# A change to a kernel

A Trainium2 kernel in Tile. Each change is traced through the code before it is run; then its result is given, and at the end why.

## The inputs

From the reference program:

~~~python
D_MODEL = 1024
BATCH = 1
SEQ = 128
DEPTH = 2
DEC_BATCH = 1
DEC_SEQ = 512
PAST_LEN = 128
GRID_W = 64
EPS = 1e-6
F32 = jnp.float32
A_HEADS = 4
A_DK = 128
A_DV = 128
A_W = A_HEADS * A_DK
CHUNK = 32
LB_FLOOR = 1e-30
NEG_BIG = -1e30
B_W = 512
B_GROUPS = 4
CONV_W = 3
C_HEADS = 8
C_NOPE = 64
C_ROPE = 32
C_V = 64
C_Q_LORA = 384
C_KV_LORA = 256
ROPE_THETA = 10000.0
Q_BLOCK = 128
D_FF = 2816
N_BRANCH = 3
IN_SIZES = (A_W, A_W, A_W, A_W, A_W, B_W, B_W, B_W, C_Q_LORA, C_KV_LORA + C_ROPE, N_BRANCH * D_MODEL)
IN_COLS = 5 * A_W + 3 * B_W + C_Q_LORA + C_KV_LORA + C_ROPE + N_BRANCH * D_MODEL
kernel_name = 'hybrid_flow_backbone_step'
_drawn_inputs = setup_inputs
def setup_inputs(seed: int = 0) -> dict:
    key = jax.random.key(seed)
    ks = jax.random.split(key, 32)
    def nrm(k, shape, scale):
        return jax.random.normal(k, shape, F32) * scale
    def gain(k, shape):
        return 1.0 + 0.05 * jax.random.normal(k, shape, F32)
    return {
        'x_prompt': nrm(ks[0], (BATCH, SEQ, D_MODEL), 1.0),
        'x_sample': nrm(ks[1], (DEC_BATCH, DEC_SEQ, D_MODEL), 1.0),
        'state_hgrn': nrm(ks[2], (DEC_BATCH, DEPTH, 2, A_HEADS, A_DK, A_DV), 0.5),
        'cache_mla': nrm(ks[3], (DEC_BATCH, DEPTH, PAST_LEN, C_KV_LORA + C_ROPE), 1.0),
        'c': nrm(ks[4], (DEC_BATCH, D_MODEL), 1.0),
        'c_ctx': nrm(ks[5], (D_MODEL,), 1.0),
        'w_ada': nrm(ks[6], (DEPTH, D_MODEL, 6 * D_MODEL), 0.3 * D_MODEL ** -0.5),
        'b_ada': nrm(ks[7], (DEPTH, 6 * D_MODEL), 0.01),
        'norm1': gain(ks[8], (DEPTH, D_MODEL)),
        'w_in': nrm(ks[9], (DEPTH, D_MODEL, IN_COLS), D_MODEL ** -0.5),
        'hgrn_lb_logits': nrm(ks[10], (DEPTH, 2, A_W), 0.5),
        'hgrn_gnorm': gain(ks[11], (DEPTH, A_DV)),
        'w_o_hgrn': nrm(ks[12], (DEPTH, A_W, D_MODEL), A_W ** -0.5),
        'conv_w': nrm(ks[13], (DEPTH, CONV_W, B_W), CONV_W ** -0.5),
        'w_o_conv': nrm(ks[14], (DEPTH, B_W, D_MODEL), B_W ** -0.5),
        'mla_q_norm': gain(ks[15], (DEPTH, C_Q_LORA)),
        'w_q_up': nrm(ks[16], (DEPTH, C_Q_LORA, C_HEADS * (C_NOPE + C_ROPE)), C_Q_LORA ** -0.5),
        'mla_kv_norm': gain(ks[17], (DEPTH, C_KV_LORA)),
        'w_kv_up': nrm(ks[18], (DEPTH, C_KV_LORA, C_HEADS * (C_NOPE + C_V)), C_KV_LORA ** -0.5),
        'w_o_mla': nrm(ks[19], (DEPTH, C_HEADS * C_V, D_MODEL), (C_HEADS * C_V) ** -0.5),
        'w_out': nrm(ks[20], (DEPTH, D_MODEL, D_MODEL), D_MODEL ** -0.5),
        'norm2': gain(ks[21], (DEPTH, D_MODEL)),
        'w_up': nrm(ks[22], (DEPTH, D_MODEL, 2 * D_FF), D_MODEL ** -0.5),
        'ffn_conv_w': nrm(ks[23], (DEPTH, CONV_W, 2 * D_FF), CONV_W ** -0.5),
        'w_down': nrm(ks[24], (DEPTH, D_FF, D_MODEL), D_FF ** -0.5),
        'final_norm': gain(ks[25], (D_MODEL,)),
    }
def setup_inputs(seed=0):
    import zlib
    import numpy as np
    out = dict(_drawn_inputs(seed))
    spreads = {}
    factors = {'state_hgrn': 8.0,
     'cache_mla': 8.0,
     'b_ada': 2.829,
     'hgrn_gnorm': 8.0,
     'mla_q_norm': 8.0,
     'w_q_up': 3.192,
     'norm2': 4.452}
    for name, (base, spread) in spreads.items():
        noise = np.random.default_rng([zlib.crc32(name.encode()), seed]).standard_normal(out[name].shape)
        drawn = base * np.exp(spread * noise) if base else spread * noise
        out[name] = __import__('jax').numpy.asarray(drawn.astype(out[name].dtype))
    for name, factor in factors.items():
        out[name] = (out[name] * factor).astype(out[name].dtype)
    return out
~~~

## The kernel

This version passes the check below. Parts that the changes do not touch are left out, as marked.

~~~python
from contextlib import ExitStack
import concourse.bass as bass
import concourse.tile as tile
from concourse import mybir
from concourse._compat import with_exitstack
F32 = mybir.dt.float32
R32 = mybir.dt.float32r
I32 = mybir.dt.int32
U8 = mybir.dt.uint8
AF = mybir.ActivationFunctionType
ALU = mybir.AluOpType
AX = mybir.AxisListType
P = 128
DEPTH = 2
TC, TS = 128, 512
T = TC + TS
TK = T + P
NCH = T // P
D = 1024
KD = D // P
HA = 4
HC = 8
FF = 2816
NFF = FF // P
EPS = 1e-6
HALF = T // 2
SEGS = (((0, TC, 0), (TC, HALF, 1)), ((HALF, T, 1),))
ALLSEGS = ((0, TC, 0), (TC, T, 1))
LO = 512 - HALF
LEVELS = (1, 2, 4, 8, 16, 32, 64)
# ... lines 31 to 35 left out
NG = 70 + 2 * NFF
@with_exitstack
def hybrid_flow_kernel(ctx: ExitStack, tc: tile.TileContext, a: dict):
    nc = tc.nc
    V, S, G, PE = nc.vector, nc.scalar, nc.gpsimd, nc.tensor
    const = ctx.enter_context(tc.tile_pool(name="const", bufs=1))
    wp = ctx.enter_context(tc.tile_pool(name="wp", bufs=4))
    mp = ctx.enter_context(tc.tile_pool(name="mp", bufs=8))
    small = ctx.enter_context(tc.tile_pool(name="small", bufs=4))
    def cload(name, shape, src, dt=F32):
        t = const.tile(list(shape), dt, name=name)
        nc.sync.dma_start(t, src)
        return t
    def pool_of(name, **kw):
        return tc.tile_pool(name=name, bufs=1, reuse_waits="tile", **kw)
    def psum_of(name):
        return pool_of(name, space=bass.MemoryType.PSUM)
    def tmp_t(name):
        return mp.tile([P, T], F32, tag="xa", name=name, bufs=8)
    def strided(t, off, dims):
        b = t[:]
        return bass.AP(b.tensor, b.offset + off, (tuple(b.ap[0]),) + tuple(dims))
    def half(j):
        return slice(j * HALF, (j + 1) * HALF)
# ... lines 60 to 68 stand in the diff
        else:
            pool, n = keep
            hi = pool.tile([P, cols], R32, tag=f"khi{cols}", name="khi", bufs=n)
            lo = pool.tile([P, cols], R32, tag=f"klo{cols}", name="klo", bufs=n)
        split(raw[:, :cols], hi[:, :cols], lo[:, :cols])
        return hi, lo
    def weights(srcs, keep=None):
        W = []
        for src in srcs:
            n = src.shape[-1] // P
            wh, wl = load_w(src, n * P, keep)
            W += [(wh[:, i * P:(i + 1) * P], wl[:, i * P:(i + 1) * P]) for i in range(n)]
# ... lines 81 to 83 left out
    def product(o, W, X, j):
        n = len(W)
        for k, ((wh, wl), (xh, xl)) in enumerate(zip(W, X, strict=True)):
            PE.matmul(o, wh, xh[:, half(j)], start=(k == 0), stop=False)
            PE.matmul(o, wh, xl[:, half(j)], start=False, stop=False)
            PE.matmul(o, wl, xh[:, half(j)], start=False, stop=(k == n - 1))
    def linear(srcs, X, evict):
        W = weights(srcs)
        for j in range(2):
            o = ps.lin()
# ... lines 94 to 111 stand in the diff
        V.tensor_scalar(out.bitcast(I32), sh, -1, 0x5F3759DF, ALU.mult, ALU.add)
        t = small.tile([P, n], F32, tag="rs_t", name="rs_t")
        for _ in range(3):
            V.tensor_tensor(t, out, out, ALU.mult)
            V.scalar_tensor_tensor(t, t, -0.5, m, ALU.mult, ALU.mult)
            V.scalar_tensor_tensor(out, t, 1.5, out, ALU.add, ALU.mult)
    def rstd_bc(sqs, n, tmp, t0, t1):
        starts = [min(c, t1 - P) for c in range(t0, t1, P)]
        nw = len(starts)
        sums = ps.one()
        for c, s0 in enumerate(starts):
            for i, s in enumerate(sqs):
                PE.matmul(sums[:, 2 * c:2 * c + 2], s[:, s0:s0 + P], ones[:, 0:2],
                          start=(i == 0), stop=(i == len(sqs) - 1))
        m = small.tile([P, NCH], F32, tag="rs_m", name="rs_m")
        V.tensor_scalar(m[:, :nw], sums[:, 0:2 * nw:2], 1.0 / n, EPS, ALU.mult, ALU.add)
        r = small.tile([P, NCH], F32, tag="rs_r", name="rs_r")
        rsqrt_small(r[:, :nw], m[:, :nw], nw)
# ... lines 130 to 213 stand in the diff
    def run(steps, n=None):
        for _ in steps:
            if n is not None:
                n -= 1
                if n <= 0:
                    return
    def ada_scale(l, which):
        sc = modT[l][:, 8 + 24 * which:16 + 24 * which, :]
        V.scalar_tensor_tensor(amul[l][:, which], sc, 1.0,
                               norms[:, l, which].unsqueeze(2).to_broadcast([P, KD, 2]), ALU.add, ALU.mult)
    class Squares:
# ... lines 225 to 228 left out
        def add(self, i, j):
            c = half(j)
            n = self.count[j]
            self.count[j] += 1
            if n < 2:
                S.activation(self.acc[n][:, c], x[i][:, c], AF.Square)
            else:
                s = self.pool.tile([P, HALF], F32, tag="sq", name="sq", bufs=2)
                S.activation(s, x[i][:, c], AF.Square)
                (G if n < KD - 2 else V).tensor_tensor(self.acc[n % 2][:, c], self.acc[n % 2][:, c], s, ALU.add)
        def rstd(self, j):
            dg = self.pool.tile([P, 3 * P], F32, tag="dg", name="dg", bufs=1)
            return rstd_bc(self.acc, D, dg, j * HALF, (j + 1) * HALF)
# ... lines 242 to 248 stand in the diff
            xh, xl = X[i]
            on_pool = i % 2 == 1
            for s0, s1, s in SEGS[j]:
                b0, b1 = s0 - j * HALF, s1 - j * HALF
                sh = modT[l][:, 24 * which + i, s:s + 1]
                V.scalar_tensor_tensor(t[:, b0:b1], x[i][:, s0:s1], amul[l][:, which, i, s:s + 1],
                                       bc[:, b0:b1], ALU.mult, ALU.mult)
                if on_pool:
                    S.activation(t[:, b0:b1], t[:, b0:b1], AF.Identity, bias=sh)
                else:
                    S.activation(xh[:, s0:s1], t[:, b0:b1], AF.Identity, bias=sh)
                    V.scalar_tensor_tensor(xl[:, s0:s1], t[:, b0:b1], sh, xh[:, s0:s1].bitcast(F32),
                                           ALU.add, ALU.subtract)
            if on_pool:
# ... lines 263 to 276 stand in the diff
        F = t640("F", 1, (P, 2, T))
        QK = t640("QK", 2, (P, 4, T))
        vT = t640("vT")
        gs = t640("gs", 2)
        def sig(o, scale=1.0):
            s = hp.tile([P, HALF], F32, tag="sg", name="sg", bufs=3)
            S.activation(s, o, AF.Sigmoid, scale=scale)
            return s
        def query(o, j, c):
            V.scalar_tensor_tensor(q[:, c], o, QSCALE, sig(o), ALU.mult, ALU.mult)
        def forget(d):
            i = d * HA + h
            def ev(o, j, c):
                s1, s2 = sig(o), sig(o, -1.0)
                S.activation(F[:, d, c], s1, AF.Identity, scale=om[:, l, i:i + 1], bias=lbm[:, l, i:i + 1])
                S.activation(QK[:, 2 + d, c], s2, AF.Identity, scale=om[:, l, i:i + 1], bias=lbd[:, l, i:i + 1])
            return ev
        def gate(o, j, c):
            V.scalar_tensor_tensor(gs[:, c], o, gnorm[:, l:l + 1], sig(o), ALU.mult, ALU.mult)
# ... lines 296 to 301 stand in the diff
    def hgrn_scan(l, h, proj, hp, st, y):
        def t640(tag, bufs=1):
            return hp.tile([P, T], F32, tag=tag, name=tag, bufs=bufs)
        q, F, QK, vT, gs = proj
        ksum = t640("kc", 2)
        G.tensor_tensor(ksum, QK[:, 2], QK[:, 3], ALU.add)
        A = t640("A")
        A3 = A.rearrange("p (c t) -> p c t", c=NCH)
        def put(level, o):
            V.copy_predicated(A3, masks[:, level].unsqueeze(1).to_broadcast([P, NCH, P]),
                              o[:, 0:T].rearrange("p (c t) -> p c t", c=NCH))
        Tot = F
        for li, hh in enumerate(LEVELS):
            nb = P // (2 * hh)
            kc = t640("kc", 2)
            S.copy(kc.rearrange("p (b two h) -> p b two h", two=2, h=hh),
                   strided(QK, 2 * T, ((2 * hh, nb * NCH), (T + hh, 2), (1, hh))))
            o = ps.two("sc")
            for c in range(NCH):
                PE.matmul(o[:, c * P:(c + 1) * P], kc[:, c * P:(c + 1) * P],
# ... lines 322 to 325 left out
            V.tensor_tensor(up, up, strided(Tot, 0, ((n, 2), (2, nblk), (0, hh))), ALU.mult)
            dn = strided(QK, 0, dims)
            V.tensor_tensor(dn, dn, strided(Tot, n + 1, ((-n, 2), (2, nblk), (0, hh))), ALU.mult)
            T2 = hp.tile([P, 2, nblk], F32, tag=f"T{hh}", name=f"T{hh}", bufs=1)
            V.tensor_tensor(T2, Tot[:, :, 0:n:2], Tot[:, :, 1:n:2], ALU.mult)
            Tot = T2
            if li == 0:
                S.copy(A, o[:, 0:T])
                o = ps.two("sc")
                for c in range(NCH):
                    PE.matmul(o[:, c * P:(c + 1) * P], ksum[:, c * P:(c + 1) * P], q[:, c * P:(c + 1) * P],
                              start=True, stop=True)
# ... lines 338 to 344 stand in the diff
        S.copy(Vt, o[:, 0:T])
        Sd = [[None] * NCH for _ in range(2)]
        for d in range(2):
            chunks = (0, 1, 2, 3) if d == 0 else (0, 4, 3, 2)
            pt = ps.one()
            for i, c in enumerate(chunks):
                PE.transpose(pt[:, i * P:(i + 1) * P], QK[:, 2 + d, c * P:(c + 1) * P], ident)
            kt = hp.tile([P, 4, P], F32, tag="kc", name="kt", bufs=2)
            S.copy(kt, pt.rearrange("p (c t) -> p c t", c=4))
            pu = ps.one()
            for i, c in enumerate(chunks):
                PE.matmul(pu[:, i * P:(i + 1) * P], kt[:, i], Vt[:, c * P:(c + 1) * P], start=True, stop=True)
            ns = hp.tile([P, 4, P], F32, tag=f"S{d}", name=f"S{d}", bufs=1)
            S.copy(ns[:, 0], pu[:, 0:P])
            nc.sync.dma_start(a["new_state"][l, d, h], ns[:, 0])
            prev = st[:, d * HA + h]
            for i, c in enumerate(chunks):
# ... lines 362 to 364 left out
                V.scalar_tensor_tensor(ns[:, i], prev, Tot[:, d, c:c + 1], pu[:, i * P:(i + 1) * P],
                                       ALU.mult, ALU.add)
                prev = ns[:, i]
            Sd[d][4 if d == 0 else 1] = prev
        po = ps.two("sc")
        for c in range(NCH):
            o = po[:, c * P:(c + 1) * P]
            cc = slice(c * P, (c + 1) * P)
            PE.matmul(o, Vt[:, cc], A[:, cc], start=True, stop=(c == 0))
            if c > 0:
                PE.matmul(o, Sd[0][c], QK[:, 1, cc], start=False, stop=False)
                PE.matmul(o, Sd[1][c], QK[:, 0, cc], start=False, stop=True)
        o = po[:, 0:T]
        sq = t640("kc", 2)
        S.activation(sq, o, AF.Square)
        V.tensor_tensor(y, o, gs, ALU.mult)
        bc = rstd_bc([sq], P, t640("og"), 0, T)
        V.tensor_tensor(y, y, bc, ALU.mult)
    PADW = T + 3
    def conv_tile(l, i, X, cp, ch, y):
        hs = tmp_t("hs")
        linear(w_main(l, G_CONV + 3 * i), X, lambda o, j, c: S.copy(hs[:, c], o))
        def mul_h(o, j, c):
            for s0, s1, s in SEGS[j]:
                V.tensor_tensor(ch[:, 1 + s + s0:1 + s + s1], o[:, s0 - j * HALF:s1 - j * HALF],
                                hs[:, s0:s1], ALU.mult)
        linear(w_main(l, G_CONV + 3 * i + 1), X, mul_h)
        n = PADW - 2
        u = y
        V.tensor_scalar(u, ch[:, 0:n], conv_w[:, l, 0, i:i + 1], None, ALU.mult)
        V.scalar_tensor_tensor(u, ch[:, 1:1 + n], conv_w[:, l, 1, i:i + 1], u, ALU.mult, ALU.add)
        V.scalar_tensor_tensor(u, ch[:, 2:2 + n], conv_w[:, l, 2, i:i + 1], u, ALU.mult, ALU.add)
        def mul_b(o, j, c):
            for s0, s1, s in SEGS[j]:
                V.tensor_tensor(y[:, s + s0:s + s1], o[:, s0 - j * HALF:s1 - j * HALF], y[:, s + s0:s + s1],
                                ALU.mult)
        linear(w_main(l, G_CONV + 3 * i + 2), X, mul_b)
    def merge(l, br, m, X, Y, h_acc, pool, first):
        th = pool.tile([P, T], F32, tag="th", name="th", bufs=2)
        linear(w_main(l, G_GATE + br * KD + m), X,
               lambda o, j, c: S.activation(th[:, c], o, AF.Tanh, scale=0.5))
        if first:
            h_acc[m] = tmp_t("h")
        dst = h_acc[m] if first else th
        linear([a["w_o"][l, br, m]], Y,
               lambda o, j, c: V.scalar_tensor_tensor(dst[:, c], th[:, c], 1.0, o, ALU.add, ALU.mult))
        if not first:
            (V if br == 0 and m >= KD - 2 else G).tensor_tensor(h_acc[m], h_acc[m], th, ALU.add)
    def mla_setup(l, X, kp):
# ... lines 414 to 420 left out
        cc = tmp_t("cc")[:, 0:2 * P].rearrange("p (k t) -> p k t", k=2)
# ... lines 422 to 424 left out
        ck = [tmp_t("ck") for _ in range(2)]
        cq = [tmp_t("cq") for _ in range(3)]
        sk, sq = tmp_t("sk"), tmp_t("sq")
# ... lines 428 to 438 left out
        for g, t, s, first in todo[:3]:
# ... lines 440 to 443 left out
        for (g, t, s, first), W in zip(todo[:3], Ws):
# ... lines 445 to 447 left out
        for g, t, s, first in todo[3:]:
            linear(w_main(l, g), X, lambda o, j, c: ev(o, j, c, t, s, first))
        t1 = tmp_t("t1")
        def rope_keys(o, j, c):
            for s0, s1, s in SEGS[j]:
                src = o[:, s0 - j * HALF:s1 - j * HALF]
# ... lines 454 to 463 left out
        bc = rstd_bc([sk], 256, dg, 0, T)
# ... lines 465 to 468 left out
        bc = rstd_bc([sq], 384, dg, 0, T)
# ... lines 470 to 488 left out
    def mla_values(l, hf, kv, kp):
        wh, wl = load_w(a["w_v"][l, hf], 512)
        Vh = kp.tile([P, TK // P, 4, P], R32, tag="Vh", name="Vh")
        for c0 in range(0, TK // P, 2):
# ... lines 493 to 499 left out
            for c in (c0, c0 + 1):
                for par in range(2):
                    src = o[:, (c - c0) * 256:(c - c0 + 1) * 256].rearrange(
# ... lines 503 to 507 left out
    def mla_keys(l, pair, kv, KT):
        wh, wl = load_w(a["w_k"][l, pair], 256)
# ... lines 510 to 520 left out
    def mla_query(l, hd, CQ, rope, kp):
# ... lines 522 to 527 left out
        def ev(o, j, c):
            S.mul(q[:, c], o, ASCALE)
            s0, s1, _ = SEGS[j][-1]
            V.scalar_tensor_tensor(t2[r:r + 32, s0:s1], o[r + 32:r + 64, s0 - j * HALF:s1 - j * HALF], ASCALE,
                                   sinT[r + 32:r + 64, s0 - TC:s1 - TC], ALU.mult, ALU.mult)
        linear([a["w_q"][l, hd]], CQ, ev)
        V.tensor_tensor(q[r:r + 32, TC:T], q[r:r + 32, TC:T], cosT[r:r + 32], ALU.mult)
        V.tensor_tensor(q[r:r + 32, TC:T], q[r:r + 32, TC:T], t2[r:r + 32, TC:T], ALU.add)
        split(q, qh, ql)
        return qh, ql
    def softmax_block(par, Q, KTp, tq, k0, nk):
# ... lines 539 to 541 left out
        o = ps.two("sc")
        hk = nk // 2 if nk > 512 else nk
        for qq, kk, st, sp in ((qh, kh, True, False), (qh, kl, False, False), (ql, kh, False, True)):
            for j in range(nk // hk):
                PE.matmul(o[:, 512 - hk + j * hk:512 + j * hk], qq[rows, tq * P:(tq + 1) * P],
                          kk[rows, k0 + j * hk:k0 + (j + 1) * hk], start=st, stop=sp)
        s = o[:, 512 - hk:512 - hk + nk]
        nmx = small.tile([P, 1], F32, tag="nmx", name="nmx")
        V.tensor_reduce(nmx, s, axis=AX.X, op=ALU.max, negate=True)
        p = tmp_t("p")
        den = small.tile([P, 1], F32, tag="den", name="den")
        S.activation(p[:, 0:nk], s, AF.Exp, bias=nmx, accum_out=den)
        V.reciprocal(den, den)
        S.mul(p[:, 0:nk], p[:, 0:nk], den)
        return p
    def transpose_block(p, nk, pth, ptl, qcol):
        o = ps.two("pt")
        n = nk // P
        for i in range(n):
            PE.transpose(o[:, i * P:(i + 1) * P], p[:, i * P:(i + 1) * P], ident)
        split(o[:, 0:nk].rearrange("p (c t) -> p c t", c=n),
              pth[:, 0:n, qcol:qcol + P], ptl[:, 0:n, qcol:qcol + P])
    def weigh_values(hd, Vh, pth, ptl, nq, kc0, nkc, y, t0, kp):
        par = hd % 2
        po = ps.one()
        for i in range(nkc):
            for x_, st, sp in ((pth, i == 0, False), (ptl, False, i == nkc - 1)):
                PE.matmul(po[:, 0:nq], Vh[:, kc0 + i, hd % 4], x_[:, i, 0:nq], start=st, stop=sp)
        a0, b0 = (0, 64) if par == 0 else (64, 0)
        tmp = kp.tile([P, HALF], F32, tag="pvt", name="pvt")
        S.copy(tmp[a0:a0 + 64, 0:nq], po[b0:b0 + 64, 0:nq])
        V.tensor_tensor(y[a0:a0 + 64, t0:t0 + nq], po[a0:a0 + 64, 0:nq], tmp[a0:a0 + 64, 0:nq], ALU.add)
    def mla_pair(pair, Qs, KT, Vh, kp, y):
# ... lines 575 to 583 left out
        for par in range(2):
            for i in range(NCH):
# ... lines 586 to 589 left out
                if pend is not None:
                    finish(pend)
                pend = (2 * pair + par, i, p, pts)
        finish(pend)
    def up_half(W, X, o, j):
        product(o[:, LO + j * HALF:LO + (j + 1) * HALF], W, X, j)
    def ffn_conv(l, g, o, fp):
        o = o[:, LO:LO + T]
        u = fp.tile([P, T], F32, tag="u", name="u", bufs=4)
        S.mul(u, o, fconv[:, l, 1, g:g + 1])
        for s0, s1, s in ALLSEGS:
            V.scalar_tensor_tensor(u[:, s0 + 1:s1], o[:, s0:s1 - 1], fconv[:, l, 0, g:g + 1], u[:, s0 + 1:s1],
                                   ALU.mult, ALU.add)
            V.scalar_tensor_tensor(u[:, s0:s1 - 1], o[:, s0 + 1:s1], fconv[:, l, 2, g:g + 1], u[:, s0:s1 - 1],
                                   ALU.mult, ALU.add)
        return u
    def ffn_act(ua, ub, fp):
        S.activation(ua, ua, AF.Silu)
        V.tensor_tensor(ua, ua, ub, ALU.mult)
        fh = fp.tile([P, T], R32, tag="fh", name="fh", bufs=7)
# ... lines 610 to 629 stand in the diff
            for i in range(KD):
                nc.scalar.dma_start(a["x_keep"][i], x[i])
        with pool_of("yp") as yp:
            yB = [yp.tile([P, T + 1], F32, tag="yB", name="yB", bufs=4) for _ in range(4)]
            yC = [yp.tile([P, T], F32, tag="yC", name="yC", bufs=4) for _ in range(4)]
            with pool_of("cp") as cp, pool_of("kp") as kp:
                pad = cp.tile([P, PADW], F32, name="pad")
                for c in (0, TC + 1, PADW - 1):
                    G.memset(pad[:, c:c + 1], 0.0)
                CQ, kv, KT, rope = mla_setup(l, X, kp)
                for pair in range(4):
                    if pair % 2 == 0:
                        Vh = mla_values(l, pair // 2, kv, kp)
                    mla_keys(l, pair, kv, KT)
# ... lines 644 to 655 stand in the diff
            with pool_of("zp") as zp:
                def split_y(br, y):
                    Y = []
                    for t in y:
                        yh = zp.tile([P, T], R32, tag="yh", name="yh", bufs=4)
                        yl = zp.tile([P, T], R32, tag="yl", name="yl", bufs=4)
                        for s0, s1, s in ALLSEGS:
                            off = s if br == 1 else 0
# ... lines 664 to 682 stand in the diff
                            next(todo)
                    for _ in todo:
                        pass
# ... lines 686 to 698 stand in the diff
            for j in range(2):
                for m in both_ways(j):
                    if j == 0:
                        W[m] = weights(w_main(l, G_OUT + m), (wo, 2 * KEEP) if m < KEEP else None)
                        nc.scalar.dma_start(new_x(m), a["xT"][m] if l == 0 else a["x_keep"][m])
                    o = ps.lin()
# ... lines 705 to 722 stand in the diff
                groups = [(s * NFF + j, 2 * j + s) for j in range(k0, k1) for s in range(2)]
                us = []
                def done(g, o):
                    us.append(ffn_conv(l, g, o, fp))
                    if len(us) == 2:
                        Y.append(ffn_act(us[0], us[1], fp))
                        us.clear()
                lead = 3 if pi == 0 else 0
                held = []
                for g, wg in groups[:lead]:
                    W = weights(w_main(l, G_UP + wg))
                    o = ps.two("f")
                    up_half(W, X, o, 0)
                    held.append((g, W, o))
                for g, W, o in held:
                    up_half(W, X, o, 1)
                    done(g, o)
                for i, (g, wg) in enumerate(groups[lead:]):
                    W = weights(w_main(l, G_UP + wg))
                    o = ps.two("f")
                    for j in range(2):
                        up_half(W, X, o, j)
                    done(g, o)
                    run(steps, 2)
                if l == 0 and last:
                    run(steps)
                    ada_scale(1, 0)
                    ada_scale(1, 1)
                W = {}
                for j in range(2):
                    for m in both_ways(j) if last else range(KD):
                        if j == 0:
                            srcs = [a["w_down"][l, m][:, k * P:min(k + 4, k1) * P] for k in range(k0, k1, 4)]
                            W[m] = weights(srcs, (fp, KEEP) if last and m < KEEP else None)
                        f = ps.two("f")
                        run(steps, 1)
                        for jj in ((j,) if last else (0, 1)):
                            o = f[:, 512 * jj:512 * jj + HALF]
                            product(o, W[m], Y, jj)
# ... lines 762 to 784 stand in the diff
    f = np.float32
    g = {k: np.asarray(v) for k, v in inp.items()}
    x = np.concatenate([g["x_prompt"][0], g["x_sample"][0]], axis=0)
    out = {"xT": x.T.reshape(KD, P, T)}
    def cols(w, kt):
        n = w.shape[1] // P
        return w.reshape(kt, P, n, P).transpose(2, 1, 0, 3).reshape(n, P, kt * P)
    swap = np.concatenate([np.arange(8, 16), np.arange(0, 8), np.arange(24, 32), np.arange(16, 24)])
    rope = np.arange(32)
    mains, wos, wqs, wks, wvs, wds, adas = [], [], [], [], [], [], []
    for l in range(DEPTH):
        wi = g["w_in"][l]
        ix = []
        for h in range(HA):
            for s in range(5):
                ix.append(np.arange(P) + s * 512 + h * P)
        for i in range(4):
            for s in (7, 6, 5):
                ix.append(np.arange(P) + s * 512 + i * P)
        ix.append(np.arange(384) + 4096)
        ix.append(np.arange(256) + 4480)
        kr = np.concatenate([rope, swap]) + 4736
        ix += [kr, kr]
        ix.append(np.arange(3072) + 4768)
        up = []
        for j in range(NFF):
            up += [np.arange(P) + j * P, np.arange(P) + FF + j * P]
        main = np.concatenate([wi[:, np.concatenate(ix)], g["w_out"][l], g["w_up"][l][:, np.concatenate(up)]], axis=1)
        main = cols(main, KD)
        mains.append(main.reshape(NG, P, 2, 512).transpose(0, 2, 1, 3))
        wos.append(np.stack([cols(g[k][l], 4) for k in ("w_o_hgrn", "w_o_conv", "w_o_mla")]))
# ... lines 816 to 820 left out
        wqs.append(cols(g["w_q_up"][l][:, np.concatenate(qi)], 3))
        kv = g["w_kv_up"][l].reshape(256, HC, P)
        wks.append(cols(kv[:, :, :64].reshape(256, 512), 2))
        v = kv[:, :, 64:].reshape(2, P, 2, 256)
        wvs.append(v.transpose(2, 1, 0, 3).reshape(2, P, 512))
        wds.append(cols(g["w_down"][l], NFF))
        ad = g["w_ada"][l].reshape(KD, P, 12, 512)
        adas.append(ad.transpose(2, 0, 1, 3))
    out.update(w_main=np.stack(mains), w_o=np.stack(wos), w_q=np.stack(wqs), w_k=np.stack(wks), w_v=np.stack(wvs),
               w_down=np.stack(wds), w_ada=np.stack(adas))
    st = g["state_hgrn"][0]
    out["state"] = st.transpose(0, 3, 1, 2, 4).reshape(DEPTH, P, 8, P)
    ca = g["cache_mla"][0]
    out["cache_c"] = ca[:, :, :256].reshape(DEPTH, P, 2, P).transpose(0, 3, 2, 1)
    cr = ca[:, :, 256:].transpose(0, 2, 1)
    out["cache_r"] = np.concatenate([cr, cr, cr, cr], axis=1)
    out["cT"] = np.stack([g["c_ctx"], g["c"][0]], axis=1).reshape(KD, P, 2).transpose(1, 0, 2)
    out["b_ada"] = g["b_ada"].reshape(DEPTH, 48, P).transpose(2, 0, 1)
    out["norms"] = np.stack([g["norm1"], g["norm2"]], axis=1).reshape(DEPTH, 2, KD, P).transpose(3, 0, 1, 2)
    out["fnorm"] = g["final_norm"].reshape(KD, P).T
    out["lbl"] = g["hgrn_lb_logits"].reshape(DEPTH, 8, P).transpose(2, 0, 1)
    out["gnorm"] = g["hgrn_gnorm"].T
    out["conv_w"] = g["conv_w"].reshape(DEPTH, 3, 4, P).transpose(3, 0, 1, 2)
    out["qn_w"] = g["mla_q_norm"].reshape(DEPTH, 3, P).transpose(2, 0, 1)
    out["kn_w"] = g["mla_kv_norm"].reshape(DEPTH, 2, P).transpose(2, 0, 1)
    out["fconv"] = g["ffn_conv_w"].reshape(DEPTH, 3, 2 * NFF, P).transpose(3, 0, 1, 2)
    out["ident"] = np.eye(P, dtype=f)
    out["sel"] = np.array([[1, 0], [0, 1], [1, 0], [0, 1]], f)
# ... lines 849 to 859 left out
    out["masks"] = np.stack([(xor >= h) & (xor < 2 * h) for h in LEVELS] + [xor == 0], axis=1).astype(f)
    return {k: np.ascontiguousarray(v) for k, v in out.items()}
_OUTS = {
    "yT": (KD, P, T),
    "new_state": (DEPTH, 2, HA, P, P),
# ... lines 865 to 890 left out
~~~

## The check

Each version is built for the chip and then run in the instruction-level simulator with its race detector on. The run must end, and the outputs must be finite and agree with the reference within bounds. A version can fail by a data race, a semaphore race, a deadlock, NaN or inf, wrong values, a read of memory that it has not written, or a refusal by the build. The simulator fills memory that was never written with NaN and refuses most reads of bytes that still belong to an earlier tile. Tile gives a tile its slot at its first write; tiles of one tag take their slots in the order in which the code first writes them, while other ready work may be reordered; a deadlock over slots is found when the kernel is built.

## Change 1, to the kernel above

~~~diff
--- before.py
+++ after.py
@@ -60,9 +60,10 @@
     def split(x, hi, lo, hi_on=None):
         (hi_on or S.copy)(hi, x)
         V.tensor_tensor(lo, x, hi.bitcast(F32), ALU.subtract)
-    def load_w(src, cols, keep=None):
-        raw = wp.tile([P, 512], F32, tag="wraw", name="wraw", bufs=4)
-        nc.sync.dma_start(raw[:, :cols], src)
+    def load_w(src, cols, keep=None, raw=None):
+        if raw is None:
+            raw = wp.tile([P, 512], F32, tag="wraw", name="wraw", bufs=4)
+            nc.sync.dma_start(raw[:, :cols], src)
         if keep is None:
             hi = wp.tile([P, 512], R32, tag="whi", name="whi", bufs=WB)
             lo = wp.tile([P, 512], R32, tag="wlo", name="wlo", bufs=WB)
@@ -94,18 +95,37 @@
             product(o, W, X, j)
             evict(o, j, half(j))
     class ps:
-        pool = None
+        lp = ctx.enter_context(tc.tile_pool(name="lp", bufs=2, space=bass.MemoryType.PSUM))
+        big = None
+        cm = None
+        BUFS = {"mla": {"sc": 2, "pt": 1}, "hgrn": {"sc": 2, "m": 1, "ad": 1}, "ffn": {"f": 3}}
+        @staticmethod
+        def phase(name):
+            if ps.cm is not None:
+                ps.cm.__exit__(None, None, None)
+            ps.name = name
+            if name is not None:
+                ps.cm = psum_of("big")
+                ps.big = ps.cm.__enter__()
+        @staticmethod
+        def bank():
+            return ps.lp.tile([P, 512], F32, tag="lin", name="lin")
         @staticmethod
         def lin():
-            return ps.pool.tile([P, 512], F32, tag="lin", name="lin", bufs=2)[:, 0:HALF]
+            return ps.bank()[:, 0:HALF]
         @staticmethod
         def two(tag):
-            return ps.pool.tile([P, 1024], F32, tag=tag, name=tag, bufs={"sc": 2, "pt": 1, "f": 3}[tag])
+            return ps.big.tile([P, 1024], F32, tag=tag, name=tag, bufs=ps.BUFS[ps.name][tag])
         @staticmethod
-        def one():
-            if ps.ffn:
-                return ps.pool.tile([P, 512], F32, tag="m", name="m", bufs=2)
-            return ps.two("pt")[:, 0:512]
+        def one(tag="m"):
+            if ps.name == "ffn":
+                return ps.bank()
+            if ps.name == "mla":
+                return ps.two("pt")[:, 0:512]
+            return ps.big.tile([P, 512], F32, tag=tag, name=tag, bufs=1)
+        @staticmethod
+        def wide():
+            return ps.two("pt" if ps.name == "mla" else "sc")
     def rsqrt_small(out, m, n):
         sh = small.tile([P, n], I32, tag="rs_i", name="rs_i")
         V.tensor_scalar(sh, m.bitcast(I32), 1, None, ALU.logical_shift_right)
@@ -130,84 +150,42 @@
         V.tensor_tensor(tmp[:, 0:nw * P].rearrange("p (c t) -> p c t", c=nw),
                         ident.unsqueeze(1).to_broadcast([P, nw, P]),
                         r[:, :nw].unsqueeze(2).to_broadcast([P, nw, P]), ALU.mult)
-        bc = ps.one() if t1 - t0 <= 512 else ps.two("pt")
+        bc = ps.one() if t1 - t0 <= 512 else ps.wide()
         for c, s0 in enumerate(starts):
             PE.matmul(bc[:, s0 - t0:s0 - t0 + P], ones, tmp[:, c * P:(c + 1) * P], start=True, stop=True)
         return bc[:, 0:t1 - t0]
     cT = cload("cT", [P, KD, 2], a["cT"])
-    ident = cload("ident", [P, P], a["ident"])
+    sel = cload("sel", [4, 2], a["sel"])
     ones = const.tile([P, P], F32, name="ones")
     G.memset(ones, 1.0)
-    sel = cload("sel", [4, 2], a["sel"])
     x = [None] * KD
     def new_x(i):
         x[i] = tmp_t("x")
         return x[i]
-    for i in range(KD):
-        nc.scalar.dma_start(new_x(i), a["xT"][i])
     cs = const.tile([P, KD, 2], F32, name="cs")
     S.activation(cs, cT, AF.Sigmoid)
     V.tensor_tensor(cs, cs, cT, ALU.mult)
     c4 = const.tile([P, KD, 4], R32, name="c4")
     split(cs, c4[:, :, 0:2], c4[:, :, 2:4], hi_on=V.tensor_copy)
-    b_ada = cload("b_ada", [P, DEPTH, 48], a["b_ada"])
-    norms = cload("norms", [P, DEPTH, 2, KD], a["norms"])
-    fnorm = cload("fnorm", [P, KD], a["fnorm"])
-    lbl = cload("lbl", [P, DEPTH, 8], a["lbl"])
-    gnorm = cload("gnorm", [P, DEPTH], a["gnorm"])
-    conv_w = cload("conv_w", [P, DEPTH, 3, 4], a["conv_w"])
-    qn_w = cload("qn_w", [P, DEPTH, 3], a["qn_w"])
-    kn_w = cload("kn_w", [P, DEPTH, 2], a["kn_w"])
-    fconv = cload("fconv", [P, DEPTH, 3, 2 * NFF], a["fconv"])
-    masks = const.tile([P, len(LEVELS) + 1, P], U8, name="masks")
-    for i in (0, 4):
-        mf = mp.tile([P, 4, P], F32, tag="Xh", name="mf")
-        nc.sync.dma_start(mf, a["masks"][:, i:i + 4])
-        V.tensor_copy(masks[:, i:i + 4], mf)
-    lbm = const.tile([P, DEPTH, 8], F32, name="lbm")
-    om = const.tile([P, DEPTH, 8], F32, name="om")
-    lbd = const.tile([P, DEPTH, 8], F32, name="lbd")
-    mx = small.tile([P, 8], F32, tag="lb0", name="mx")
-    V.tensor_tensor(mx, lbl[:, 0], lbl[:, 1], ALU.max)
-    e = small.tile([P, DEPTH, 8], F32, tag="lb1", name="e")
-    for l in range(DEPTH):
-        V.tensor_tensor(e[:, l], lbl[:, l], mx, ALU.subtract)
-    S.activation(e, e, AF.Exp)
-    den = small.tile([P, 8], F32, tag="lb0", name="den")
-    V.tensor_tensor(den, e[:, 0], e[:, 1], ALU.add)
-    V.reciprocal(den, den)
-    pr = small.tile([P, DEPTH, 8], F32, tag="lb1", name="pr")
-    for l in range(DEPTH):
-        V.tensor_tensor(pr[:, l], e[:, l], den, ALU.mult)
-    lb = small.tile([P, DEPTH, 8], F32, tag="lb1", name="lb")
-    V.tensor_tensor(lb[:, 0], pr[:, 0], pr[:, 0], ALU.subtract)
-    V.tensor_tensor(lb[:, 1], pr[:, 0], pr[:, 1], ALU.add)
-    V.tensor_tensor(lb[:, 1], lb[:, 1], pr[:, 0], ALU.subtract)
-    V.tensor_scalar(lbm, lb, 1e-30, None, ALU.max)
-    V.tensor_scalar(om, lb, -1.0, 1.0, ALU.mult, ALU.add)
-    V.tensor_tensor(lbd, lb, lbm, ALU.subtract)
     modT = [const.tile([P, 48, 2], F32, name=f"mod{l}") for l in range(DEPTH)]
     amul = [const.tile([P, 2, KD, 2], F32, name=f"amul{l}") for l in range(DEPTH)]
-    def ada_steps(l, groups, psum, parts, spare):
-        n = 4 if parts else 2
+    def ada_steps(l, groups, psum, spare, whole=None):
         for g in groups:
             o = psum()
+            if whole is not None:
+                big = whole.tile([P, KD, 512], F32, tag="ada", name="ada", bufs=4)
+                nc.sync.dma_start(big, a["w_ada"][l, g].rearrange("k p c -> p k c"))
             for k in range(KD):
-                if parts:
-                    wh, wl = load_w(a["w_ada"][l, g, k], 512)
-                    PE.matmul(o[0:4, :], c4[:, k, :], wh, start=(k == 0), stop=False)
-                    PE.matmul(o[0:4, :], c4[:, k, :], wl, start=False, stop=(k == KD - 1))
-                else:
-                    raw = wp.tile([P, 512], F32, tag="wraw", name="wraw", bufs=4)
-                    nc.sync.dma_start(raw, a["w_ada"][l, g, k])
-                    PE.matmul(o[0:2, :], cs[:, k, :], raw, start=(k == 0), stop=(k == KD - 1))
+                wh, wl = load_w(a["w_ada"][l, g, k], 512, raw=None if whole is None else big[:, k])
+                PE.matmul(o[0:4, :], c4[:, k, :], wh, start=(k == 0), stop=False)
+                PE.matmul(o[0:4, :], c4[:, k, :], wl, start=False, stop=(k == KD - 1))
                 if k < KD - 1:
                     yield
             m4 = spare()
-            S.copy(m4[0:n], o[0:n, :])
+            S.copy(m4[0:4], o[0:4, :])
             p2 = ps.one()
             for j in range(4):
-                PE.matmul(p2[:, 2 * j:2 * j + 2], m4[0:n, j * P:(j + 1) * P], sel[0:n], start=True, stop=True)
+                PE.matmul(p2[:, 2 * j:2 * j + 2], m4[0:4, j * P:(j + 1) * P], sel, start=True, stop=True)
             V.tensor_tensor(modT[l][:, 4 * g:4 * g + 4, :], p2[:, 0:8].rearrange("p (j s) -> p j s", s=2),
                             b_ada[:, l, 4 * g:4 * g + 4].unsqueeze(2).to_broadcast([P, 4, 2]), ALU.add)
             yield
@@ -242,7 +220,7 @@
     def new_X():
         return [(mp.tile([P, T], R32, tag="Xh", name="Xh"), mp.tile([P, T], R32, tag="Xl", name="Xl"))
                 for _ in range(KD)]
-    def mod_norm(l, which, sq, j, X):
+    def norm_steps(l, which, sq, j, X):
         bc = sq.rstd(j)
         for i in range(KD):
             t = sq.pool.tile([P, HALF], F32, tag="nt", name="nt", bufs=3)
@@ -263,14 +241,22 @@
                 c = half(j)
                 S.copy(xh[:, c], t)
                 G.tensor_tensor(xl[:, c], t, xh[:, c].bitcast(F32), ALU.subtract)
+            yield
     KEEP = KD - 3
     def both_ways(j):
         return list(range(KD)) if j == 0 else list(range(KD - 1, KEEP - 1, -1)) + list(range(KEEP))
+    def out_steps(sq, j):
+        bc = sq.rstd(j)
+        for i in range(KD):
+            t = sq.pool.tile([P, HALF], F32, tag="nt", name="nt", bufs=3)
+            V.scalar_tensor_tensor(t, x[i][:, half(j)], fnorm[:, i:i + 1], bc, ALU.mult, ALU.mult)
+            nc.sync.dma_start(a["yT"][i, :, half(j)], t)
+            yield
     def add_gated(l, m, gate, o, j):
         for s0, s1, s in SEGS[j]:
             V.scalar_tensor_tensor(x[m][:, s0:s1], o[:, s0 - j * HALF:s1 - j * HALF],
                                    modT[l][:, gate + m, s:s + 1], x[m][:, s0:s1], ALU.mult, ALU.add)
-    def hgrn_project(l, h, X, hp):
+    def hgrn_project(l, h, X, hp, steps):
         def t640(tag, bufs=1, shape=(P, T)):
             return hp.tile(list(shape), F32, tag=tag, name=tag, bufs=bufs)
         q = t640("q")
@@ -296,6 +282,7 @@
         evs = (query, forget(0), forget(1), lambda o, j, c: S.copy(vT[:, c], o), gate)
         for i, ev in enumerate(evs):
             linear(w_main(l, G_HG + 5 * h + i), X, ev)
+            run(steps, 1)
             if i in (1, 2):
                 V.tensor_tensor(QK[:, 2 - i], q, F[:, i - 1], ALU.mult)
         return q, F, QK, vT, gs
@@ -338,7 +325,7 @@
                 put(len(LEVELS), o)
             else:
                 put(li, o)
-        o = ps.two("pt")
+        o = ps.wide()
         for c in range(NCH):
             PE.transpose(o[:, c * P:(c + 1) * P], vT[:, c * P:(c + 1) * P], ident)
         Vt = t640("Vt")
@@ -610,20 +597,60 @@
         fl = fp.tile([P, T], R32, tag="fl", name="fl", bufs=7)
         split(ua, fh, fl)
         return fh, fl
-    ps.ffn = False
-    pp = psum_of("pm0")
-    ps.pool = pp.__enter__()
-    run(ada_steps(0, range(4), lambda: ps.two("sc")[:, 0:512], False,
-                  lambda: mp.tile([P, 512], F32, tag="Xh", name="m4")))
-    ada_scale(0, 0)
+    ident = cload("ident", [P, P], a["ident"])
+    b_ada = cload("b_ada", [P, DEPTH, 48], a["b_ada"])
+    norms = cload("norms", [P, DEPTH, 2, KD], a["norms"])
+    ps.phase("mla")
     npool = pool_of("np0")
     sq = Squares(npool.__enter__())
+    with pool_of("ap") as ap:
+        start = ada_steps(0, range(4), lambda: ps.two("sc")[:, 0:512],
+                          lambda: mp.tile([P, 512], F32, tag="Xh", name="m4"), ap)
+        run(start, 2 * KD)
+        for i in range(KD):
+            nc.scalar.dma_start(new_x(i), a["xT"][i])
+        run(start)
+        ada_scale(0, 0)
     for j in range(2):
         for i in range(KD):
             sq.add(i, j)
     X = new_X()
     for j in range(2):
-        mod_norm(0, 0, sq, j, X)
+        run(norm_steps(0, 0, sq, j, X))
+    fnorm = cload("fnorm", [P, KD], a["fnorm"])
+    lbl = cload("lbl", [P, DEPTH, 8], a["lbl"])
+    gnorm = cload("gnorm", [P, DEPTH], a["gnorm"])
+    conv_w = cload("conv_w", [P, DEPTH, 3, 4], a["conv_w"])
+    qn_w = cload("qn_w", [P, DEPTH, 3], a["qn_w"])
+    kn_w = cload("kn_w", [P, DEPTH, 2], a["kn_w"])
+    fconv = cload("fconv", [P, DEPTH, 3, 2 * NFF], a["fconv"])
+    masks = const.tile([P, len(LEVELS) + 1, P], U8, name="masks")
+    for i in (0, 4):
+        mf = mp.tile([P, 4, P], F32, tag="Xh", name="mf")
+        nc.sync.dma_start(mf, a["masks"][:, i:i + 4])
+        V.tensor_copy(masks[:, i:i + 4], mf)
+    lbm = const.tile([P, DEPTH, 8], F32, name="lbm")
+    om = const.tile([P, DEPTH, 8], F32, name="om")
+    lbd = const.tile([P, DEPTH, 8], F32, name="lbd")
+    mx = small.tile([P, 8], F32, tag="lb0", name="mx")
+    V.tensor_tensor(mx, lbl[:, 0], lbl[:, 1], ALU.max)
+    e = small.tile([P, DEPTH, 8], F32, tag="lb1", name="e")
+    for l in range(DEPTH):
+        V.tensor_tensor(e[:, l], lbl[:, l], mx, ALU.subtract)
+    S.activation(e, e, AF.Exp)
+    den = small.tile([P, 8], F32, tag="lb0", name="den")
+    V.tensor_tensor(den, e[:, 0], e[:, 1], ALU.add)
+    V.reciprocal(den, den)
+    pr = small.tile([P, DEPTH, 8], F32, tag="lb1", name="pr")
+    for l in range(DEPTH):
+        V.tensor_tensor(pr[:, l], e[:, l], den, ALU.mult)
+    lb = small.tile([P, DEPTH, 8], F32, tag="lb1", name="lb")
+    V.tensor_tensor(lb[:, 0], pr[:, 0], pr[:, 0], ALU.subtract)
+    V.tensor_tensor(lb[:, 1], pr[:, 0], pr[:, 1], ALU.add)
+    V.tensor_tensor(lb[:, 1], lb[:, 1], pr[:, 0], ALU.subtract)
+    V.tensor_scalar(lbm, lb, 1e-30, None, ALU.max)
+    V.tensor_scalar(om, lb, -1.0, 1.0, ALU.mult, ALU.add)
+    V.tensor_tensor(lbd, lb, lbm, ALU.subtract)
     for l in range(DEPTH):
         npool.__exit__(None, None, None)
         if l > 0:
@@ -644,12 +671,7 @@
                     Qs = [mla_query(l, 2 * pair + par, CQ, rope, kp) for par in range(2)]
                     mla_pair(pair, Qs, KT, Vh, kp, yC[pair])
                     conv_tile(l, pair, X, cp, pad, yB[pair])
-                    if l == 0:
-                        run(ada_steps(0, (4 + 2 * pair, 5 + 2 * pair),
-                                      lambda: ps.pool.tile([P, 512], F32, tag="lin", name="lin", bufs=2), False,
-                                      lambda: tmp_t("m4")[:, 0:512]))
-            if l == 0:
-                ada_scale(0, 1)
+            ps.phase("hgrn")
             yA = [None] * 4
             h_acc = [None] * KD
             H = [None] * KD
@@ -664,19 +686,23 @@
                             split(t[:, s0 + off:s1 + off], yh[:, s0:s1], yl[:, s0:s1])
                         Y.append((yh, yl))
                     return Y
+                steps = ada_steps(0, range(4, 12), lambda: ps.one("ad"),
+                                  lambda: cur[-1].tile([P, T], F32, tag="th", name="m4", bufs=2)[:, 0:512]) if l == 0 else iter(())
                 def early_merges(pool):
                     for br, y, first in ((2, yC, True), (1, yB, False)):
                         Y = split_y(br, y)
                         for m in range(KD):
                             merge(l, br, m, X, Y, h_acc, pool, first)
+                            run(steps, 2)
                             yield
                 with pool_of("hp") as hp:
+                    cur = [hp]
                     st = hp.tile([P, 8, P], F32, name="st")
                     nc.sync.dma_start(st, a["state"][l])
                     todo = early_merges(hp)
                     next(todo)
                     for h in range(HA):
-                        proj = hgrn_project(l, h, X, hp)
+                        proj = hgrn_project(l, h, X, hp, steps)
                         yA[h] = yp.tile([P, T], F32, tag="yC", name="yA", bufs=4)
                         hgrn_scan(l, h, proj, hp, st, yA[h])
                         for _ in range((2, 4, 4, 5)[h]):
@@ -686,13 +712,18 @@
                 hq = pool_of("hq", side="right")
                 hq_ = hq.__enter__()
                 with pool_of("tp") as tp:
+                    cur.append(tp)
                     Y = split_y(0, yA)
                     for m in range(KD):
                         merge(l, 0, m, X, Y, h_acc, tp, False)
+                        run(steps, 2)
                         H[m] = [hq_.tile([P, T], R32, tag=t, name=t, bufs=KD) for t in ("Hh", "Hl")]
                         hh, hl = H[m]
                         S.mul(hh, h_acc[m], 0.5)
                         V.scalar_tensor_tensor(hl, h_acc[m], 0.5, hh.bitcast(F32), ALU.mult, ALU.subtract)
+                    if l == 0:
+                        run(steps)
+                        ada_scale(0, 1)
         with pool_of("np2") as pool, pool_of("wo") as wo:
             sq = Squares(pool)
             W = {}
@@ -705,18 +736,19 @@
                     product(o, W[m], H, j)
                     add_gated(l, m, 16, o, j)
                     sq.add(m, j)
+                    if j == 1:
+                        run(first, 1)
                 if j == 0:
                     X = new_X()
-                mod_norm(l, 1, sq, j, X)
+                    first = norm_steps(l, 1, sq, 0, X)
+            run(first)
+            run(norm_steps(l, 1, sq, 1, X))
         hq.__exit__(None, None, None)
-        pp.__exit__(None, None, None)
-        pp = psum_of(f"pf{l}")
-        ps.pool = pp.__enter__()
-        ps.ffn = True
+        ps.phase("ffn")
         npool = pool_of("np0")
         sq = Squares(npool.__enter__())
         with pool_of("fp") as fp:
-            steps = ada_steps(1, range(12), ps.one, True, lambda: fp.tile([P, 512], F32, tag="m4", name="m4")) if l == 0 else iter(())
+            steps = ada_steps(1, range(12), ps.one, lambda: fp.tile([P, 512], F32, tag="m4", name="m4")) if l == 0 else iter(())
             for pi, (k0, k1) in enumerate(FFPARTS):
                 last = pi == len(FFPARTS) - 1
                 Y = []
@@ -762,23 +794,19 @@
                             add_gated(l, m, 40, o, jj)
                             if last:
                                 sq.add(m, jj)
+                                if jj == 1:
+                                    run(first, 1)
                     if not last:
                         break
-                    if l + 1 < DEPTH:
-                        if j == 0:
+                    if j == 0:
+                        if l + 1 < DEPTH:
                             X = new_X()
-                        mod_norm(l + 1, 0, sq, j, X)
-                    else:
-                        bc = sq.rstd(j)
-                        for i in range(KD):
-                            t = sq.pool.tile([P, HALF], F32, tag="nt", name="nt", bufs=3)
-                            V.scalar_tensor_tensor(t, x[i][:, half(j)], fnorm[:, i:i + 1], bc, ALU.mult, ALU.mult)
-                            nc.sync.dma_start(a["yT"][i, :, half(j)], t)
-        pp.__exit__(None, None, None)
-        if l + 1 < DEPTH:
-            pp = psum_of(f"pm{l + 1}")
-            ps.pool = pp.__enter__()
-            ps.ffn = False
+                            first = norm_steps(l + 1, 0, sq, 0, X)
+                        else:
+                            first = out_steps(sq, 0)
+            run(first)
+            run(norm_steps(l + 1, 0, sq, 1, X) if l + 1 < DEPTH else out_steps(sq, 1))
+        ps.phase("mla" if l + 1 < DEPTH else None)
     npool.__exit__(None, None, None)
 def _host_layout(inp):
     import numpy as np
~~~

### Trace

1. The diff, hunk by hunk.
 - `load_w` gains `raw=None`. A passed `raw` skips the "wraw" tile and its DMA.
 - `class ps`: a persistent PSUM pool `lp` (tag "lin", 2 bufs), a phase pool `big` (mla: sc 2, pt 1; hgrn: sc 2, m 1, ad 1; ffn: f 3), and new `bank`, `one(tag)`, `wide`.
 - `rstd_bc` takes `ps.wide()` for spans above 512.
 - Constant loads, masks, lower bounds and the x loads leave the prologue. `ada_steps` always uses the four-row split path, with an optional whole-group tile "ada".
 - `mod_norm` becomes generator `norm_steps`; `out_steps` is new.
 - `hgrn_project` takes `steps`, and `hgrn_scan` transposes into `ps.wide()`.
 - New prologue: `ident`, `b_ada`, `norms`, phase "mla", pool "ap", ada, x, squares, `X = new_X()`, both norms, then the remaining constants, `masks` included.
 - The mla ada run is dropped; "hgrn" phase; steps with spare tag "th"; `cur`.
 - wo and FFN: the half-0 norm is spread over the j=1 loop.

2. PSUM sum. `lp` is 2 × 2 KiB, which is 2 banks. mla: 2·2 + 2 = 6. hgrn: 4 + 1 + 1 = 6. ffn: 3·2 = 6. Each phase totals 8 banks of the 8 that the Trainium skill's PSUM page gives per partition, so the pools fit.

3. `load_w` with `raw=big[:, k]`. The tile is `[P, KD, 512]`, its slice is `[P, 512]`, and `raw[:, :cols]` with 512 columns is the whole of it. The writer is `nc.sync.dma_start(big, a["w_ada"][l, g].rearrange("k p c -> p k c"))`. The host array is (12, KD, P, 512), so the shapes match and the partition is dim 0 of the SBUF side. Four groups use four "ada" slots of 16 KiB, with no reuse. Written before read.

4. The ada matmul. `c4[:, k, :]` is `[128, 4]`, the output is `o[0:4, :]`, and `m4[0:4]` against `sel` `[4, 2]` sums the hi and lo rows: columns (hi0, hi1, lo0, lo1) meet rows (1,0), (0,1), (1,0), (0,1). First trip g=0, k=0 has `start=True`; the last, k=7, has the stop. In phase mla `o` is an "sc" tile and `p2` is "pt", so the two never share a bank. The values agree.

5. Is a PSUM tile held while its own tag is asked for again without a slot? In hgrn "ad" is held over yields, but only ada asks for it. "m": `pt` is copied to `kt` before `pu` is written, and `pu` is read before the next `pt`. At the scan's end `po` and the wide `bc` take both "sc" slots, which is two of two. In the wo loop the first norm's `bc` keeps "m" over eight `run(first, 1)` calls; the steps were drained by `run(steps)`, and no other "m" tile comes before `run(norm_steps(l, 1, sq, 1, X))`. In ffn `o` and `p2` take the two "lin" slots. At the last part the steps are drained before `first` starts. These counts hold.

6. Name order. `ident`, `b_ada` and `norms` are assigned before `run(start, 2 * KD)`. `cur = [hp]` precedes `next(todo)`, and `cur.append(tp)` precedes the next `run(steps, 2)`. `first` is set at the end of j=0 and used at j=1. No name is read early.

7. SBUF tag "Xh". `mp` has `bufs=8`, and `new_X` makes `mp.tile([P, T], R32, tag="Xh", name="Xh")` eight times, so X takes 8 slots of 8. The moved mask loop asks for the same tag: `mf = mp.tile([P, 4, P], F32, tag="Xh", name="mf")`. Before the change that loop ran ahead of `new_X()`. Now where does it stand? It comes after `run(norm_steps(0, 0, sq, j, X))` for j = 0 and 1.
 Running the slots: the four `m4` tiles of `start` are written first, read by the `p2` matmuls and released. Norm j=0, i=0 writes `xh` by `S.activation(xh[:, s0:s1], ...)`, slot 1 taken; i=1 writes it by `S.copy(xh[:, c], t)`, slot 2; i=7 takes slot 8. j=1 writes the same eight tiles. Then `nc.sync.dma_start(mf, a["masks"][:, 0:4])` is the ninth live first write of the tag.

8. Can one X tile be released before `mf` needs its slot? X is read in layer 0 by `mla_setup(l, X, kp)`, `conv_tile(l, pair, X, ...)`, `hgrn_project(l, h, X, hp, steps)` for h = 0..3, the merges of `early_merges` between the heads, and finally `merge(l, 0, m, X, Y, h_acc, tp, False)` in the "tp" block. `linear` multiplies over all eight (`zip(W, X, strict=True)`), so no X[i] is free until the br=0 merge of m = 7 has read it.

9. Does that merge depend on `mf`? `V.tensor_copy(masks[:, i:i + 4], mf)` reads it. `put` then does `V.copy_predicated(A3, masks[:, level]...)` in `hgrn_scan`. A feeds `PE.matmul(o, Vt[:, cc], A[:, cc], ...)`, which gives `yA[h]`, then `split_y(0, yA)`, then the br=0 merges. Even earlier, X is read by project h=1, which the code issues after scan h=0 and which shares "q", "F" and "vT" slots (one buffer each) with head 0.
 The ring is: `mf` waits for an X slot; the X release waits for head 1's projection; that waits for head 0's tiles, held by a scan which waits for `masks`; `masks` waits for `mf`.

10. Might the scheduler write `mf` before X, since its DMA has no data dependence? Tiles of one tag are first written in code order, and X[0..7] come first. Reordering other ready work therefore does not break the ring. The second `mf` (i = 4) would queue behind the first, which changes nothing. "Xh" has no ninth buffer: neither call passes `bufs`, so the pool's 8 holds.

11. Remaining places. Half-0 norm during j=1: `add_gated` writes `x[m]` columns 320..639 while `norm_steps` reads 0..319, so they are disjoint. `amul[0][:, 1]` is written by `ada_scale(0, 1)` at the end of "tp", before the wo loop. "th" has 2 buffers, and `m4` is copied and consumed inside one step. These are sound.

12. Weighing. The one fault found is the ninth "Xh" tile, asked for while all eight X tiles stay live until work that needs the masks. It holds on every schedule and concerns slots only, so the build should meet it before any simulation. The forecast is a deadlock found at build time.

Verdict before the run: it deadlocks (chance of passing: 3 in 100).

### Result

The version deadlocked.

~~~text
DeadlockException: Deadlock detected!
Tile mf_578 (needed by I-579, InstDMACopy from kernel.py::630) is waiting for a slot of tag 'Xh' of pool 'mp' (bufs=8); all of that tag's slots are held by Xh_397, Xh_399, Xh_401, Xh_403, Xh_405, Xh_407, Xh_409, Xh_411.
Tile yh_6397 (needed by I-6399, InstTensorCopy from kernel.py::61) is waiting for a slot of tag 'yh' (without tag= or offset=, a tile's tag is its name) of pool 'zp' (bufs=4); all of that tag's slots are held by yh_3650, yh_3656, yh_3662, yh_3668.
Tile sc_4225 (needed by I-4226, InstMatmult from kernel.py::308) is waiting for a slot of tag 'sc' (without tag= or offset=, a tile's tag is its name) of pool 'big' (bufs=2); all of that tag's slots are held by sc_4203, sc_4212.
Tile T2_5058 (needed by I-5059, InstTensorTensor from kernel.py::317) is waiting for a slot of tag 'T2' (without tag= or offset=, a tile's tag is its name) of pool 'hp' (bufs=1); all of that tag's slots are held by T2_4220.
Tile vT_4624 (needed by I-4905, InstTensorCopy from kernel.py::282) is waiting for a slot of tag 'vT' (without tag= or offset=, a tile's tag is its name) of pool 'hp' (bufs=1); all of that tag's slots are held by vT_3794.
Tile lin_4952 (needed by I-4953, InstMatmult from kernel.py::88) is waiting for a slot of tag 'lin' (without tag= or offset=, a tile's tag is its name) of pool 'lp' (bufs=2); all of that tag's slots are held by lin_4880, lin_4906.
Tile whi_5344 (needed by I-5346, InstTensorCopy from kernel.py::61) is waiting for a slot of tag 'whi' (without tag= or offset=, a tile's tag is its name) of pool 'wp' (bufs=6); all of that tag's slots are held by whi_4942, whi_4948, whi_5221, whi_5227, whi_5286, whi_5338.
Tile wraw_5452 (needed by I-5453, InstDMACopy from kernel.py::66) is waiting for a slot of tag 'wraw' (without tag= or offset=, a tile's tag is its name) of pool 'wp' (bufs=4); all of that tag's slots are held by wraw_5342, wraw_5401, wraw_5435, wraw_5443.
[cut]
~~~

## Trying a fix

Steps 7 to 10 found this fault: mf_578 is the ninth "Xh" tile, and Xh_397 to Xh_411 are the eight X tiles that fill bufs=8. The repair has to write both mf tiles before X; moving the mask loop alone does so.

~~~diff
--- before.py
+++ after.py
@@ -615,4 +615,9 @@
         for i in range(KD):
             sq.add(i, j)
+    masks = const.tile([P, len(LEVELS) + 1, P], U8, name="masks")
+    for i in (0, 4):
+        mf = mp.tile([P, 4, P], F32, tag="Xh", name="mf")
+        nc.sync.dma_start(mf, a["masks"][:, i:i + 4])
+        V.tensor_copy(masks[:, i:i + 4], mf)
     X = new_X()
     for j in range(2):
@@ -625,9 +630,4 @@
     kn_w = cload("kn_w", [P, DEPTH, 2], a["kn_w"])
     fconv = cload("fconv", [P, DEPTH, 3, 2 * NFF], a["fconv"])
-    masks = const.tile([P, len(LEVELS) + 1, P], U8, name="masks")
-    for i in (0, 4):
-        mf = mp.tile([P, 4, P], F32, tag="Xh", name="mf")
-        nc.sync.dma_start(mf, a["masks"][:, i:i + 4])
-        V.tensor_copy(masks[:, i:i + 4], mf)
     lbm = const.tile([P, DEPTH, 8], F32, name="lbm")
     om = const.tile([P, DEPTH, 8], F32, name="om")
~~~

Each mf tile now needs only its DMA and one tensor_copy into masks, so its slot is free again before all eight X tiles must be held. No tile is added and no size changes, so the space totals stay. The remaining risk is a fault that the deadlock hid, in the "ad" and "th" tiles of the ada steps or in the interleaved norms; their slot counts hold on the printed lines. Chance of passing: 86 in 100.

The patched version passed the check.

The run confirms the cause and that the mask loop's place alone was the fault; the patched version was not run on a chip. The patch removes the ring. X tiles that take the slots of the two `mf` tiles again wait for the copies into `masks`, as before change 1; those copies need nothing of X. It gives up only the late place of the mask load and its two copies; the other constants that change 1 put after the norms stay there. The try's words that the repair "has to write both mf tiles before X" are too strict: a tag of its own for `mf` would also take the X slots out of the ring, if the space allows it; that is untested.

## Why change 1 failed

The rule is that tiles of one tag take slots in the order of their first writes, and a slot frees only after its tile's last access. The first half is the check's own statement; the second fits the message, in which the X tiles still hold every slot. Before the change the mask loop stood ahead of `new_X()`, so the release of `mf` waited only for the copies into `masks`, which need nothing of X.

On a chip. The build stops while the instructions are being ordered, so no program exists and nothing reaches a chip.

The trace in hindsight. The forecast of a deadlock at build time was right, and steps 7 to 10 decided it.

The result settles the doubt of step 10: reordering did not place `mf` ahead of X. The later-phase findings in steps 5 and 11 were not tested by the failing run; the patched version keeps those lines and passed.

To carry over. When a change moves a setup load that borrows another tile's tag, count the tag's slots at the new place, and check whether the tiles holding them can be released without the data that the load brings.
